# A change to a kernel

A Trainium2 kernel in raw Bass. Each change is traced through the code before it is run; then its result is given, and at the end why.

## The inputs

From the reference program:

~~~python
D_MODEL = 1024
BATCH = 1
SEQ = 256
DEPTH = 2
CHUNK = 64
N_MEM = 256
D_MIX = D_MODEL
D_GLA = D_MIX // 2
D_SGU = D_MIX - D_GLA
GLA_HEADS = 4
D_QK = D_GLA // 2
GLA_DK = D_QK // GLA_HEADS
GLA_DV = D_GLA // GLA_HEADS
GATE_RANK = 16
GATE_TEMP = 16.0
SGU_GROUPS = 4
SGU_BLOCK = 128
SGU_CH = D_SGU // SGU_GROUPS
XATTN_HEADS = 4
XATTN_DH = D_MODEL // XATTN_HEADS
N_EXPERTS = 16
N_EXPERT_GROUPS = 4
EXPERTS_PER_GROUP = N_EXPERTS // N_EXPERT_GROUPS
TOP_K = 2
D_EXPERT = D_MODEL // 2
DN_ALPHA = (2.0 * DEPTH) ** 0.25
DN_BETA = (8.0 * DEPTH) ** -0.25
LN_EPS = 1e-5
RMS_EPS = 1e-6
D_IN = 2 * D_QK + 2 * D_GLA + GATE_RANK + 2 * D_SGU
DEPTH_2 = 1
F32 = jnp.float32
EPS = 1e-6
PLE_DIM = 256
A_HEADS = 8
A_HEAD_DIM = 64
A_WIDTH = A_HEADS * A_HEAD_DIM
MOBA_BLOCK = 256
MOBA_TOPK = 3
MOBA_QCHUNK = 16
SSD_D_INNER = D_MODEL
SSD_HEAD_DIM = 64
SSD_HEADS = SSD_D_INNER // SSD_HEAD_DIM
SSD_GROUPS = 2
SSD_D_STATE = 128
SSD_CONV = 4
SSD_CHUNK = 256
MOE_GROUPS = 4
OFF_Q = 0
def setup_inputs(seed=0):
    out = dict(first_inputs(seed))
    for name, value in second_inputs(seed + 1).items():
        if name != "x":
            out[name + "_2"] = value
    return out
def setup_inputs(seed=0):
    import zlib
    import numpy as np
    out = dict(_drawn_inputs(seed))
    spreads = {}
    factors = {'d_skip_2': 5.133,
     'ssd_norm_g_2': 3.056,
     'ffn_norm_g_2': 2.682,
     'b_rg_2': 4.382,
     'b_re_2': 8.0,
     'final_norm_g_2': 2.857}
    for name, (base, spread) in spreads.items():
        noise = np.random.default_rng([zlib.crc32(name.encode()), seed]).standard_normal(out[name].shape)
        drawn = base * np.exp(spread * noise) if base else spread * noise
        out[name] = jnp.asarray(drawn.astype(out[name].dtype))
    for name, factor in factors.items():
        out[name] = (out[name] * factor).astype(out[name].dtype)
    return out
~~~

## The kernel

This version passes the check below. Parts that the changes do not touch are left out, as marked.

~~~python
from contextlib import ExitStack
import concourse.bass as bass
from concourse import mybir
F32 = mybir.dt.float32
F32R = mybir.dt.float32r
ACT = mybir.ActivationFunctionType
ALU = mybir.AluOpType
AX = mybir.AxisListType.X
P = 128
CHUNK_COLS = 2048
RAW = 4
UNIT = 1024
SPLIT = 6
SLOTS = 4
NEG = -1.0e30
class Counter:
    def __init__(self, eng, sem):
        self.eng, self.sem, self.n = eng, sem, 0
    def link(self, ins):
        self.n += 1
        ins.then_inc(self.sem, 1)
        self.eng.wait_ge(self.sem, self.n)
def build(nc, a, out):
    DEPTH, D = a["w_in"].shape[0], a["w_in"].shape[1]
    T = a["x"].shape[1]
    TT = T // P
    KC = D // P
    NE, FF = a["w_gate"].shape[1], a["w_gate"].shape[3]
    FC = FF // P
    DQK = a["w_a2"].shape[2]
    DGLA = a["gla_norm_g"].shape[1]
    RANK = a["w_a2"].shape[1]
    DSGU = a["sgu_ln_g"].shape[1]
    GH = 4
    DK, DV = DQK // GH, DGLA // GH
    LCH = 64
    SG = a["w_s"].shape[1]
    XH = 4
    XD = D // XH
    ALPHA = (2.0 * DEPTH) ** 0.25
    LN_EPS, RMS_EPS = 1e-5, 1e-6
    GATE_TEMP = 16.0
    AH, AD = 8, 64
    SH = a["a_log_2"].shape[1]
    SP = D // SH
    SGR = 2
    CONV = a["conv_w_2"].shape[1]
    CDIM = a["conv_w_2"].shape[2]
    CB = CDIM // P
    XB_BLOCKS = CDIM // 512
    PLE = a["p_2"].shape[3]
    PAIRS = GH // 2
    NCH = T // LCH
    O_Q, O_V, O_R, O_A = 0, 2 * DQK, 2 * DQK + DGLA, 2 * DQK + 2 * DGLA
    O_U = O_A + RANK
    O_VS = O_U + DSGU
    O_Q2, O_K2, O_V2, O_Z2, O_XB2 = 0, 512, 1024, 1536, 1536 + D
    O_DT2 = O_XB2 + CDIM
    O_GA2 = O_DT2 + SH
    O_GB2 = O_GA2 + D
    def cols(w, c0, j):
        return w.rearrange("(p c) n -> p c n", p=P)[:, 4 * j:4 * j + 4, c0:c0 + 512]
    def rows_pc(w, j):
        return w.rearrange("(p c) n -> p c n", p=P)[:, 2 * j:2 * j + 2, :]
    def rows_cp(w, j):
        return w.rearrange("(c p) n -> p c n", p=P)[:, 2 * j:2 * j + 2, :]
    stream = []
    n_units = 0
    last_of_job = {}
    plain_before = {}
    plain = 0
    lows_before = {}
    lows = 0
    job = {}
    turns = [0] * SLOTS
    next_slot = 0
    moe_at = []
    def plan_job(*names):
        nonlocal next_slot
        for name in names:
            job[name] = (next_slot, turns[next_slot])
            turns[next_slot] += 1
            next_slot = (next_slot + 1) % SLOTS
    def plan_dense(sources, *names):
        nonlocal n_units, plain, lows
        plan_job(*names)
        stream.extend(sources)
        for k in range(2 * len(sources)):
            plain_before[n_units] = plain
            lows_before[n_units] = lows
            lows += 1
            if k == 2 * len(sources) - 1:
                last_of_job[n_units] = names[-1]
            else:
                plain += 1
            n_units += 1
    T_SLOT, G_SLOT, U_SLOT, Y0_SLOT = 0, 1, 2, 3
    TURNS_PER_EXPERT = (2, 1, 1, 1)
    H_SLOT, Y_SLOT, SUM_SLOTS = 0, 1, (2, 3)
    OWN = P // 2
    PAIR = 2
    UNITS = 12
    POOLED = (7, 11)
    BY_DVE = UNITS - len(POOLED)
    def dve_lows(j):
        return j + 1 - sum(u <= j for u in POOLED)
    def plan_moe(gate, up, down):
        nonlocal n_units, plain, lows, next_slot
        moe_at.append((n_units, list(turns), plain, lows))
        stream.append(("experts", gate, up, down))
        n_units += UNITS * NE
        plain += (UNITS - 3) * NE
        lows += BY_DVE * NE
        for s in range(SLOTS):
            turns[s] += TURNS_PER_EXPERT[s] * NE
        next_slot = 0
    for l in range(DEPTH):
        L = f"{l}."
        plan_job(L + "xT0", L + "xT1")
        w = a["w_in"][l]
        for name, c0, small in (("qk", O_Q, ("aT", "z", "memT0", "memT1")), ("v", O_V, ("wsT", "decay", "qT")),
                                ("vs", O_VS, ("kv0", "kv1")), ("u", O_U, ("mix_sgu", "o0", "o1")), ("r", O_R, ())):
            plan_dense([cols(w, c0, j) for j in range(2)], L + name)
            if l == 0 and name == "qk":
                plan_job("colc")
            plan_job(*[L + s for s in small])
        plan_job(L + "yT0", L + "yT1")
        plan_dense([rows_pc(a["w_out"][l], j) for j in range(4)], L + "h0", L + "h1")
        for b in range(2):
            plan_dense([cols(a["wk_x"][l], 512 * b, j) for j in range(2)], L + f"k{b}a", L + f"k{b}b")
        plan_job(L + "x1T0", L + "x1T1")
        plan_dense([rows_pc(a["wv_x"][l], j) for j in range(4)], L + "xv0", L + "xv1")
        for b in range(2):
            plan_dense([cols(a["wq_x"][l], 512 * b, j) for j in range(2)], L + f"q{b}a", L + f"q{b}b")
        plan_job(L + "s0", L + "s1", L + "pT0", L + "pT1", L + "oT0", L + "oT1")
        plan_dense([rows_cp(a["wo_x"][l], j) for j in range(4)], L + "xh0", L + "xh1")
        plan_job(L + "x2T0", L + "x2T1", L + "routerT", L + "router", L + "pos")
        plan_moe(a["w_gate"][l], a["w_up"][l], a["w_down"][l])
    w = a["w_in_2"][0]
    plan_job("2.xT0", "2.xT1")
    HB = 4
    columns = {"q": O_Q2, "k": O_K2, "v": O_V2} | {f"xb{b}": O_XB2 + 512 * b for b in range(XB_BLOCKS)}
    columns |= {f"{g}{b}": c0 + 512 * b for g, c0 in (("z", O_Z2), ("ga", O_GA2), ("gb", O_GB2)) for b in range(2)}
    between = {"q": ("dtT", "dt"), "v": ("s0",), "xb0": ("pT0", "s1"), "xb1": ("oT0", "pT1", "s2"), "xb2": ("oT1", "pT2", "s3"),
               "z0": ("oT2", "pT3", "cs"), "z1": ("oT3", "csT", "cb", "xs0", "xs1"), "ga0": ("csb0",), "ga1": ("y0", "csb1"),
               "gb0": ("y1", "csb2"), "gb1": ("y2", "csb3")}
    for name, c0 in columns.items():
        jobs = ("a", "b") if name[0] in "qkx" else ("",)
        plan_dense([cols(w, c0, j) for j in range(2)], *[f"2.{name}{ab}" for ab in jobs])
        plan_job(*[f"2.{small}" for small in between.get(name, ())])
    plan_dense([rows_cp(a["w_out_a_2"][0], j) for j in range(2)], "2.ya0", "2.ya1")
    plan_job("2.y3")
    plan_job("2.uT0", "2.uT1")
    plan_dense([rows_pc(a["w_out_b_2"][0], j) for j in range(4)], "2.yb0", "2.yb1")
    plan_job("2.mT0", "2.mT1")
    plan_dense([rows_pc(a["w_out_2"][0], j) for j in range(4)], "2.h0", "2.h1")
    plan_job("2.x1T0", "2.x1T1", "2.routerT", "2.router", "2.pos")
    plan_moe(a["w_gate_2"][0], a["w_up_2"][0], a["w_down_2"][0])
    plan_job("2.pT")
    plan_dense([a["w_ple_proj_2"][0].rearrange("(p c) n -> p c n", p=P)], "2.pp0", "2.pp1")
    plan_job("2.x2T0", "2.x2T1")
    plan_dense([rows_pc(a["w_ple_gate_2"][0], j) for j in range(4)], "2.pg0", "2.pg1")
    N_UNITS = n_units
    with ExitStack() as ctx:
        def sb(name, shape, dt=F32):
            return ctx.enter_context(nc.sbuf_tensor(name, shape, dt))
        def sem(name):
            return ctx.enter_context(nc.semaphore(name))
        raw = sb("raw", [P, RAW, CHUNK_COLS])
        w_high = sb("w_high", [P, SPLIT, UNIT], F32R)
        w_low = sb("w_low", [P, SPLIT, UNIT], F32R)
        act_high = sb("act_high", [P, KC, T], F32R)
        act_low = sb("act_low", [P, KC, T], F32R)
        aux_high = sb("aux_high", [P, KC, T], F32R)
        aux_low = sb("aux_low", [P, KC, T], F32R)
        x = sb("x_res", [P, TT, D])
        W0, W1, W2, W3 = (sb(f"work{i}", [P, 2048]) for i in range(4))
        GA, GB = sb("gate_a", [P, 2048]), sb("gate_b", [P, 2048])
        XB = sb("xbc", [P, CB * T])
        norm_p = sb("norm_params", [P, 2, D])
        ident = sb("ident", [P, P])
        tri = sb("tri", [P, TT, T])
        dist = sb("dist", [P, P + T])
        later = sb("later", [P, P])
        half = sb("half", [P, 2])
        NARROW = DEPTH * RANK + 2 * NE + SH + 4
        nar_high = sb("nar_high", [P, KC, NARROW], F32R)
        nar_low = sb("nar_low", [P, KC, NARROW], F32R)
        colc = sb("colc", [P, (CONV + 1) * CB + DEPTH * SG])
        bias = sb("bias", [P, 16 + 20 + 3 * SH])
        st = sb("stats", [P, 812])
        hT = sb("hT", [P, FC, P], F32R)
        picked = sb("picked", [P, TT, PAIR, P], F32R)
        spread = sb("spread", [P, PAIR, T], F32R)
        slot_no = sb("slot_no", [P, OWN])
        csT = W2[0:SH, HB * 384:HB * 384 + T]
        ps = ctx.enter_context(nc.psum_tensor("ps", [P, 2 * SLOTS, 512], F32))
        loaded = [sem(f"loaded{i}") for i in range(RAW)]
        high_ready, low_ready, unit_used = sem("high_ready"), sem("low_ready"), sem("unit_used")
        filled = [sem(f"filled{i}") for i in range(SLOTS)]
        free = [sem(f"free{i}") for i in range(SLOTS)]
        names = """ident_ready x_loaded small_loaded narrow_loaded norm_loaded mixp_loaded mem_loaded rows_loaded p_loaded
            consts_ready pool_low narrow_high narrow_ready act_chain dve_chain pool_chain turned_high normed
            soft_ready kdec_ready osq_ready vnorm_ready ymix_ready
            smax_ready exp_ready p_ready router_max router_exp moe_added
            conv_done xbc_ready dt_soft dt_ready e_ready m_ready u_ready usq_ready m2_ready
            arg_ready arg_exp stored picks_ready routed tok_high tok_low""".split()
        S = {n: sem(n) for n in names}
        (picks_made, xh_filled, xl_filled, xh_packed, xl_packed, own_used, gu_copied, hidden_filled, silu_done, hidden_done,
         hidden_high, hidden_low, spread_filled, spread_copied, gates_copied, y_high_done, y_low_done, sums_done, sum_copied) = (
            [sem(f"{n}{m}") for m in range(DEPTH + 1)] for n in
            """picks_made xh_filled xl_filled xh_packed xl_packed own_used gu_copied hidden_filled silu_done hidden_done
            hidden_high hidden_low spread_filled spread_copied gates_copied y_high_done y_low_done sums_done sum_copied""".split())
        def slot_ps(name):
            s = job[name][0]
            return ps[:, 2 * s:2 * s + 2, :].rearrange("p b n -> p (b n)")
        def slot_banks(name):
            s = job[name][0]
            return ps[:, 2 * s:2 * s + 2, :]
        def wait_full(eng, name):
            slot, turn = job[name]
            eng.wait_ge(filled[slot], turn + 1)
        def wait_released(eng, name):
            slot, turn = job[name]
            eng.wait_ge(free[slot], turn + 1)
        def frees(ins, name):
            ins.then_inc(free[job[name][0]], 1)
        def wait_unit_used(eng, n):
            if n in last_of_job:
                wait_full(eng, last_of_job[n])
            else:
                eng.wait_ge(unit_used, plain_before[n] + 1)
        def wait_expert_unit(eng, m, p, k, j):
            _, at, before, _ = moe_at[m]
            if j % 4 != 3:
                per = UNITS - 3
                eng.wait_ge(unit_used, per * PAIR * p + (before + per * k + 3 * (j // 4) + j % 4 + 1))
            elif j == 3:
                eng.wait_ge(filled[G_SLOT], PAIR * p + (at[G_SLOT] + k + 1))
            elif j == 7:
                eng.wait_ge(filled[U_SLOT], PAIR * p + (at[U_SLOT] + k + 1))
            else:
                eng.wait_ge(filled[T_SLOT], 2 * PAIR * p + (at[T_SLOT] + 2 * k + 2))
        def wait_own_unit(eng, m, p, k, j):
            eng.wait_ge(own_used[m], UNITS * PAIR * p + (UNITS * k + j + 1))
        def wait_expert_low(eng, m, p, k, j):
            if j in POOLED:
                n = len(POOLED)
                eng.wait_ge(S["pool_low"], n * PAIR * p + (n * (NE * m + 1 + k) + POOLED.index(j) + 1))
            else:
                eng.wait_ge(low_ready, BY_DVE * PAIR * p + (moe_at[m][3] + BY_DVE * k + dve_lows(j)))
        def raw_unit(u):
            return raw[:, u // 2 % RAW, UNIT * (u % 2):UNIT * (u % 2) + UNIT]
        def split_unit(u):
            return w_high[:, u % SPLIT, :], w_low[:, u % SPLIT, :]
        N_A = [l * RANK for l in range(DEPTH)]
        N_R = DEPTH * RANK
        N_DT = N_R + NE
        N_RE = N_DT + SH
        nar_raw = W3[:, 0:KC * NARROW].rearrange("p (c n) -> p c n", c=KC)
        b_router = bias[:, 0:16]
        b_re = bias[:, 16:36]
        dt_bias = bias[:, 36:36 + SH]
        neg_a = bias[:, 36 + SH:36 + 2 * SH]
        d_skip = bias[:, 36 + 2 * SH:36 + 3 * SH]
        rows_raw = W2[0:colc.shape[1], 0:P]
        conv_w = [colc[:, k * CB:(k + 1) * CB] for k in range(CONV)]
        conv_b = colc[:, CONV * CB:(CONV + 1) * CB]
        b_s = [colc[:, (CONV + 1) * CB + l * SG:(CONV + 1) * CB + (l + 1) * SG] for l in range(DEPTH)]
        qk = W0[:, 0:1024].rearrange("p (t n) -> p t n", t=TT)
        v_gla = W0[:, 1024:2048].rearrange("p (t n) -> p t n", t=TT)
        silu_r = W1[:, 0:1024].rearrange("p (t n) -> p t n", t=TT)
        gelu_u = W1[:, 1024:2048].rearrange("p (t n) -> p t n", t=TT)
        gelu_v = W2[:, 0:1024].rearrange("p (t n) -> p t n", t=TT)
        log_a = W2[:, 1024:1536].rearrange("p (t n) -> p t n", t=TT)
        k_dec = W2[:, 1536:2048].rearrange("p (t n) -> p t n", t=TT)
        ymix = W3[:].rearrange("p (t n) -> p t n", t=TT)
        state = GA[:, 0:1024].rearrange("p (a c n) -> p a c n", a=PAIRS, c=NCH)
        soft = GA[:, 1024:1536].rearrange("p (t n) -> p t n", t=TT)
        aT = GA[0:RANK + 1, 1600:1600 + T]
        qT_gla = GB[:, 0:512].rearrange("p (a t) -> p a t", a=PAIRS)
        wsT = GB[:, 512:1024].rearrange("p (g t) -> p g t", g=SG)
        ws_raw = GB[:, 1024:1536].rearrange("p (g t) -> p g t", g=SG)
# ... lines 284 to 339 left out
        PADW = T + CONV - 1
# ... lines 341 to 352 left out
        def bcast(vec, n):
            return vec.rearrange("(a n) -> a n", a=1).to_broadcast([P, n])
# ... lines 355 to 362 left out
        def _(sp):
# ... lines 364 to 375 left out
            for src in stream:
# ... lines 377 to 381 left out
                with sp.Fori(0, NE // PAIR) as p:
                    for k in range(PAIR):
                        for j in range(6):
# ... lines 385 to 388 left out
                            u = 2 * (last % 6) + 1
                            wait_expert_low(sp, m, p, last // 6, u + 1 if u + 2 in POOLED else u)
                            at = n + 6 * k + j
                            dst = raw[:, at % RAW, :].rearrange("p (c n) -> p c n", c=c)
# ... lines 393 to 400 left out
        def _(pool):
# ... lines 402 to 412 left out
            def load_small():
                nconv = CONV * CB
                pool.dma_start(rows_raw[0:nconv], a["conv_w_2"][0].rearrange("k (b p) -> (k b) p", p=P)).then_inc(S["rows_loaded"], 16)
                pool.dma_start(rows_raw[nconv:nconv + CB], a["conv_b_2"][0].rearrange("(b p) -> b p", p=P)).then_inc(S["rows_loaded"], 16)
                pool.dma_start(rows_raw[nconv + CB:nconv + CB + DEPTH * SG], a["b_s"].rearrange("l g p -> (l g) p")).then_inc(S["rows_loaded"], 16)
                for dst, vec in ((b_router, a["b_router"]), (b_re[:, 0:NE], a["b_re_2"][0]), (b_re[:, NE:NE + 4], a["b_rg_2"][0]),
                               (dt_bias, a["dt_bias_2"][0]), (neg_a, a["a_log_2"][0]), (d_skip, a["d_skip_2"][0])):
                    pool.dma_start(dst, bcast(vec, vec.shape[0])).then_inc(S["small_loaded"], 16)
            def load_mix_params(l):
                for dst, vec in ((gn_g, a["gla_norm_g"]), (sln_g, a["sgu_ln_g"]), (sln_b, a["sgu_ln_b"])):
                    pool.dma_start(dst, bcast(vec[l], 512)).then_inc(S["mixp_loaded"], 16)
                pool.dma_start(w_a2[0:RANK], a["w_a2"][l]).then_inc(S["mixp_loaded"], 16)
                pool.dma_start(w_a2[RANK:RANK + 1], a["b_a"][l].rearrange("(a n) -> a n", a=1)).then_inc(S["mixp_loaded"], 16)
                pool.dma_start(ws_raw, a["w_s"][l].rearrange("g t s -> t g s")).then_inc(S["mixp_loaded"], 16)
            def load_norm(k):
                if k:
                    pool.wait_ge(S["normed"], TT * k)
                g, b = norms[k]
                pool.dma_start(norm_p[:, 0, :], bcast(g, D)).then_inc(S["norm_loaded"], 16)
                if b is not None:
                    pool.dma_start(norm_p[:, 1, :], bcast(b, D)).then_inc(S["norm_loaded"], 16)
            def expert_lows(m):
                with pool.Fori(0, NE // PAIR) as p:
                    for j in [UNITS * k + j for k in range(PAIR) for j in POOLED]:
                        u = moe_at[m][0] + j
                        pool.wait_ge(high_ready, UNITS * PAIR * p + (u + 1))
                        nc.gpsimd.tensor_tensor(split_unit(u)[1], raw_unit(u), split_unit(u)[0].bitcast(F32), ALU.subtract).then_inc(S["pool_low"], 1)
            def load_layer(l):
                pool.dma_start(mem_tok, a["mem"][0].rearrange("(t p) n -> p t n", p=P)).then_inc(S["mem_loaded"], 16)
                load_mix_params(l)
# ... lines 443 to 458 left out
            nc.gpsimd.memset(st[:], 0.0).then_inc(S["consts_ready"], 1)
            pool.sem_inc(S["pool_low"], len(POOLED))
            load_norm(0)
            for l in range(DEPTH):
# ... lines 463 to 476 left out
        def _(pe):
            n = 0
            def begin(name):
                slot, turn = job[name]
                if turn:
                    pe.wait_ge(free[slot], turn)
            def full(ins, name):
                ins.then_inc(filled[job[name][0]], 1)
            def three(out, hl_l, hl_r, first, last):
                (lh, ll), (rh, rl) = hl_l, hl_r
                pe.matmul(out, lh, rh, start=first, stop=False)
                pe.matmul(out, lh, rl, start=False, stop=False)
                return pe.matmul(out, ll, rh, start=False, stop=last)
            def unit_ready(n):
                pe.wait_ge(low_ready, lows_before[n] + 1)
            def weights(n, lo, hi):
                return w_high[:, n % SPLIT, lo:hi], w_low[:, n % SPLIT, lo:hi]
            def operand(pair, c, lo, hi):
                return pair[0][:, c, lo:hi], pair[1][:, c, lo:hi]
            MAIN, AUX = (act_high, act_low), (aux_high, aux_low)
# ... lines 497 to 553 left out
            def turn(src, name, width):
                C = width // P
                begin(name)
                dst = slot_ps(name).rearrange("p (c t) -> p c t", t=T)
                for c in range(C):
                    for t in range(TT):
                        i = pe.transpose(dst[:, c, t * P:t * P + P], src[:, t, c::C], ident[:])
                full(i, name)
            def narrow_turned(name, c0, width):
                begin(name)
                for c in range(KC):
                    i = three(slot_ps(name)[0:width, 0:T], (nar_high[:, c, c0:c0 + width], nar_low[:, c, c0:c0 + width]),
                              operand(MAIN, c, 0, T), c == 0, c == KC - 1)
                full(i, name)
            def narrow(name, c0, width):
                narrow_turned(name + "T", c0, width)
                begin(name)
                wait_released(pe, name + "T")
                for t in range(TT):
                    i = pe.transpose(slot_ps(name)[:, t * width:t * width + width], narT[0:width, t * P:t * P + P], ident[0:width, 0:width])
                full(i, name)
            def experts(m):
                nonlocal n
                pe.wait_ge(S["routed"], m + 1)
                with pe.If(pe.value_load(crowded[0:1, 0:1], min_val=0, max_val=1) == 0):
                    experts_own(m)
                with pe.Else():
                    experts_all(m)
                n = moe_at[m][0] + UNITS * NE
            def experts_all(m):
                n0, at, _, _ = moe_at[m]
                G, U, TS, Y0 = (ps[:, 2 * s:2 * s + 2, :] for s in (G_SLOT, U_SLOT, T_SLOT, Y0_SLOT))
                with pe.Fori(0, NE // PAIR) as p:
                    for e_of_pair in range(PAIR):
                        for part, (slot, dst) in enumerate(((G_SLOT, G), (U_SLOT, U))):
                            pe.wait_ge(free[slot], PAIR * p + (e_of_pair + at[slot]))
                            for j in range(4):
                                k = 4 * part + j
                                wait_expert_low(pe, m, p, e_of_pair, k)
                                for c in range(2):
# ... lines 594 to 616 left out
            def experts_own(m):
                n0, at, _, _ = moe_at[m]
                HS, YS = (ps[:, 2 * s:2 * s + 2, :] for s in (H_SLOT, Y_SLOT))
                SUMS = [ps[:, 2 * s:2 * s + 2, :] for s in SUM_SLOTS]
                flat = lambda b: b.rearrange("p b n -> p (b n)")
                def gather(dst, part, signal):
                    for c in range(KC):
                        for t in range(TT):
                            i = pe.matmul(flat(dst)[:, c * PAIR * OWN:(c + 1) * PAIR * OWN], x_tok[part][:, t, c::KC], picked[:, t, :, 0:OWN],
                                          start=(t == 0), stop=(t == TT - 1))
                    i.then_inc(signal, 1)
                def gate_up(p, k):
                    for part in range(2):
                        for j in range(4):
                            u = n0 + 4 * part + j
                            wait_expert_low(pe, m, p, k, 4 * part + j)
                            for c in range(2):
                                for half_w in range(2):
                                    i = pe.matmul(HS[:, part, :], act_high[:, 2 * j + c, k % PAIR * P:k % PAIR * P + P],
                                                  weights(u, 512 * c, 512 * c + 512)[half_w], start=(j + c + half_w == 0), stop=(j + c + half_w == 5))
                            i.then_inc(own_used[m], 1)
                def hidden_turned(e):
                    for part in range(2):
                        pe.wait_ge(gu_copied[m], 2 * e + (part + 1))
                        for f in range(FC):
                            at_f = (part * FC + f) * OWN
                            i = pe.matmul(HS[:, 0, at_f:at_f + OWN], gu_own[:, part * FF + f:(part + 1) * FF:FC], twice, start=True, stop=True)
                    i.then_inc(hidden_filled[m], 1)
                def slots_turned():
                    for k in range(PAIR):
                        for t in range(TT):
                            pe.transpose(HS[:, 1, k * T + t * P:k * T + t * P + P], picked[:, t, k, :].bitcast(F32), ident[:])
                    for k in range(PAIR):
                        for t in range(TT):
                            i = pe.matmul(YS[:, 0, k * NE:k * NE + NE], picked[:, t, k, :].bitcast(F32), gates[:, t, :], start=(t == 0), stop=(t == TT - 1))
                    i.then_inc(spread_filled[m], 1)
# ... lines 653 to 723 left out
            def operand_ready(*names):
                for name in names:
                    wait_released(pe, name)
            pe.wait_ge(S["ident_ready"], 1)
            pe.wait_ge(S["x_loaded"], 16)
            for l in range(DEPTH):
                L = f"{l}."
# ... lines 731 to 843 left out
            def scores(k):
                begin(f"2.s{k}")
                for t in range(TT):
                    for par in range(2):
                        rows = slice(AD * par, AD * par + AD)
                        at = slice(0, P) if t == 0 else slice(P, P + T)
                        i = pe.matmul(slot_banks(f"2.s{k}")[:, par, at], q2T[rows, k, t * P:t * P + P], k2T[rows, k, 0:P * (t + 1)], start=True, stop=True)
                full(i, f"2.s{k}")
# ... lines 852 to 861 left out
            def values_mixed(k):
                begin(f"2.oT{k}")
                wait_released(pe, f"2.pT{k}")
                for par in range(2):
                    cols_h = slice((2 * k + par) * AD, (2 * k + par + 1) * AD)
                    dst = slot_banks(f"2.oT{k}")[AD * par:AD * par + AD, 0, :]
                    pe.matmul(dst[:, 0:T], v2[:, 0, cols_h], p2T[:, par, 0:T], start=True, stop=False)
                    i = pe.matmul(dst[:, P:T], v2[:, 1, cols_h], p2T[:, par, T:T + P], start=False, stop=True)
                full(i, f"2.oT{k}")
            def cumulative():
                begin("2.cs")
                pe.wait_ge(S["dt_ready"], 1)
                for t in range(TT):
                    for b in range(t + 1):
                        i = pe.matmul(slot_ps("2.cs")[:, t * SH:t * SH + SH], tri[:, b, t * P:t * P + P], da[:, b, :], start=(b == 0), stop=(b == t))
                full(i, "2.cs")
            def sources():
                begin("2.csT")
                wait_released(pe, "2.cs")
                for t in range(TT):
                    i = pe.transpose(slot_ps("2.csT")[0:SH, t * P:t * P + P], cs[:, t, :], ident[:])
                full(i, "2.csT")
                begin("2.cb")
                pe.wait_ge(S["xbc_ready"], XB_BLOCKS)
                for g in range(SGR):
                    dst = slot_banks("2.cb")[:, g, :]
                    bT, cT = xbcT[:, D // P + g, :], xbcT[:, D // P + SGR + g, :]
                    pe.matmul(dst[:, 0:T], bT[:, 0:P], cT, start=True, stop=True)
                    i = pe.matmul(dst[:, T:T + P], bT[:, P:T], cT[:, P:T], start=True, stop=True)
                full(i, "2.cb")
                for t in range(TT):
                    begin(f"2.xs{t}")
                    for b in range(D // P):
                        i = pe.transpose(slot_ps(f"2.xs{t}")[:, b * P:b * P + P], xbcT[:, b, t * P:t * P + P], ident[:])
                    full(i, f"2.xs{t}")
            def decays(k):
                wait_released(pe, "2.csT")
                begin(f"2.csb{k}")
                for h in range(HB):
                    sel = ident[0:SH, HB * k + h:HB * k + h + 1].to_broadcast([SH, P])
                    i = pe.matmul(slot_ps(f"2.csb{k}")[:, h * T:h * T + T], sel, csT, start=True, stop=True)
                full(i, f"2.csb{k}")
            def scanned(k):
                begin(f"2.y{k}")
                pe.wait_ge(S["m_ready"], k + 1)
                operand_ready("2.xs0", "2.xs1")
                for h in range(HB):
                    hh = HB * k + h
                    for t in range(TT):
                        dst = slot_banks(f"2.y{k}")[:, t, h * SP:h * SP + SP]
                        if t == 0:
                            i = pe.matmul(dst, decay2[:, h, 0:P], xdt[:, 0, hh * SP:hh * SP + SP], start=True, stop=True)
                        else:
                            pe.matmul(dst, decay2[:, h, P:T], xdt[:, 0, hh * SP:hh * SP + SP], start=True, stop=False)
                            i = pe.matmul(dst, decay2[:, h, T:T + P], xdt[:, 1, hh * SP:hh * SP + SP], start=False, stop=True)
                full(i, f"2.y{k}")
            dense_turned("2.q")
            narrow("2.dt", N_DT, SH)
            dense_turned("2.k")
            dense_cols("2.v")
            operand_ready("2.qa", "2.qb", "2.ka", "2.kb", "2.v")
            scores(0)
            dense_turned("2.xb0")
            weights_turned(0)
            scores(1)
            for b in (1, 2):
                dense_turned(f"2.xb{b}")
                values_mixed(b - 1)
                weights_turned(b)
                scores(b + 1)
            dense_cols("2.z0")
            values_mixed(2)
            weights_turned(3)
            cumulative()
            dense_cols("2.z1")
            values_mixed(3)
            sources()
            dense_cols("2.ga0")
            decays(0)
            for k, name in enumerate(("2.ga1", "2.gb0", "2.gb1")):
                dense_cols(name)
                scanned(k)
                decays(k + 1)
            operand_ready(*[f"2.oT{k}" for k in range(AH // 2)])
            dense_rows(("2.ya0", "2.ya1"), 2, AUX)
            scanned(3)
            turn_tiles(zs, ("2.uT0", "2.uT1"), S["normed"], TT * (3 * DEPTH + 1))
            operand_ready("2.uT0", "2.uT1")
            dense_rows(("2.yb0", "2.yb1"), 4, AUX)
            turn_tiles(ga, ("2.mT0", "2.mT1"), S["m2_ready"])
            operand_ready("2.mT0", "2.mT1")
            dense_rows(("2.h0", "2.h1"), 4)
            turn_tiles(h_tok, ("2.x1T0", "2.x1T1"), S["normed"], TT * (3 * DEPTH + 2))
            operand_ready("2.x1T0", "2.x1T1")
            narrow("2.router", N_RE, NE + 4)
            places("2.pos", DEPTH)
            experts(DEPTH)
            pe.wait_ge(S["p_loaded"], 16)
            turn(p_tok, "2.pT", PLE)
            operand_ready("2.pT")
            dense_rows(("2.pp0", "2.pp1"), 1, AUX)
            turn_tiles(x, ("2.x2T0", "2.x2T1"), S["moe_added"])
            operand_ready("2.x2T0", "2.x2T1")
            dense_rows(("2.pg0", "2.pg1"), 4)
            assert n == N_UNITS
        @block.scalar
        def _(act):
            chain = Counter(act, S["act_chain"])
            n = 0
            A = nc.scalar.activation
            def split(count):
                nonlocal n
                for _ in range(count):
                    if n < N_UNITS:
                        c = n // 2
                        act.wait_ge(loaded[c % RAW], 16 * (c // RAW + 1))
                        if n >= SPLIT:
                            wait_unit_used(act, n - SPLIT)
                        A(split_unit(n)[0], raw_unit(n), ACT.Copy).then_inc(high_ready, 1)
                    n += 1
            def turned_high(dst, names, width=4):
                for k, name in enumerate(names):
                    wait_full(act, name)
                    src = slot_ps(name)[:, 0:width * T].rearrange("p (c t) -> p c t", t=T)
                    A(dst[:, width * k:width * k + width, :], src, ACT.Copy).then_inc(S["turned_high"], 1)
            def tiles_high(dst, names):
                for t, name in enumerate(names):
                    wait_full(act, name)
                    A(dst[:, :, t * P:t * P + P], slot_ps(name).rearrange("p (c s) -> p c s", s=P), ACT.Copy).then_inc(S["turned_high"], 1)
            def narrow_copied(name, width):
                wait_full(act, name + "T")
                frees(A(narT[0:width], slot_ps(name + "T")[0:width, 0:T], ACT.Copy), name + "T")
            def read_out(name, dst, func=ACT.Copy, scale=1.0, width=512):
                wait_full(act, name)
                frees(A(dst, slot_banks(name)[:, :, 0:width], func, scale=scale), name)
            def experts(m):
                nonlocal n
                act.wait_ge(S["routed"], m + 1)
                with act.If(act.value_load(crowded[0:1, 0:1], min_val=0, max_val=1) == 0):
                    experts_own(m)
                with act.Else():
                    experts_all(m)
                n = moe_at[m][0] + UNITS * NE + SPLIT
            def high(m, p, k, j, wait_used):
                u = moe_at[m][0] + UNITS * k + j + SPLIT
                c = u // 2
                per_pair = UNITS // 2 * PAIR // RAW
                act.wait_ge(loaded[c % RAW], 16 * per_pair * p + 16 * (c // RAW + 1))
                wait_used(act, m, p, k, j)
                A(split_unit(u)[0], raw_unit(u), ACT.Copy).then_inc(high_ready, 1)
            def experts_all(m):
                n0, at, _, _ = moe_at[m]
                G, TS = ps[:, 2 * G_SLOT:2 * G_SLOT + 2, :], ps[:, 2 * T_SLOT:2 * T_SLOT + 2, :]
                with act.Fori(0, NE // PAIR) as p:
                    for k in range(PAIR):
                        for j in range(3):
                            high(m, p, k, j, wait_expert_unit)
                        act.wait_ge(filled[G_SLOT], PAIR * p + (k + (at[G_SLOT] + 1)))
                        act.wait_ge(free[U_SLOT], PAIR * p + (k + at[U_SLOT]))
                        A(silu_g, G, ACT.Silu).then_inc(free[G_SLOT], 1)
                        for j in range(3, 8):
                            high(m, p, k, j, wait_expert_unit)
                        act.wait_ge(filled[T_SLOT], 2 * PAIR * p + (2 * k + (at[T_SLOT] + 1)))
                        A(aux_high[:, 0:FC, :], TS.rearrange("p b n -> p (b n)").rearrange("p (c t) -> p c t", t=T),
                          ACT.Copy).then_inc(S["turned_high"], 1)
                        for j in range(8, UNITS):
                            high(m, p, k, j, wait_expert_unit)
            def experts_own(m):
                HS, YS = (ps[:, 2 * s:2 * s + 2, :] for s in (H_SLOT, Y_SLOT))
                flat = lambda b: b.rearrange("p b n -> p (b n)")
                def packed(p):
                    act.wait_ge(xh_filled[m], p + 1)
                    A(x_own[:, :, :, 0, :], flat(YS).rearrange("p (c k s) -> p c k s", c=KC, k=PAIR), ACT.Copy).then_inc(xh_packed[m], 1)
                    act.wait_ge(xl_filled[m], p + 1)
                    A(x_own[:, :, :, 1, :], flat(HS).rearrange("p (c k s) -> p c k s", c=KC, k=PAIR), ACT.Copy).then_inc(xl_packed[m], 1)
                def highs(p, k, j0, j1):
                    for j in range(j0, j1):
                        high(m, p, k, j, wait_own_unit)
                def gate_up(p, k):
                    for part in range(2):
                        highs(p, k, 3 * part, 3 * part + 3)
                        wait_own_unit(act, m, p, k, 4 * part + 3)
                        A(gu_own[:, part * FF:part * FF + FF], HS[:, part, :], ACT.Copy).then_inc(gu_copied[m], 1)
                    highs(p, k, 6, 7)
                def hidden(e):
                    act.wait_ge(hidden_filled[m], e + 1)
                    A(siluT, HS[:, 0, 0:FC * OWN], ACT.Silu).then_inc(silu_done[m], 1)
                    act.wait_ge(hidden_done[m], e + 1)
                    A(hT[:, :, 0:OWN], hidT.rearrange("p (c s) -> p c s", c=FC), ACT.Copy).then_inc(hidden_high[m], 1)
                def output(p, k):
                    highs(p, k, 7, 11)
                    wait_own_unit(act, m, p, k, 11)
                    A(y_high, flat(YS), ACT.Copy, scale=slot_gate[:, k:k + 1]).then_inc(y_high_done[m], 1)
                    highs(p, k, 11, 12)
                def places_turned(p):
                    act.wait_ge(spread_filled[m], p + 1)
                    A(spread[:], HS[:, 1, :].rearrange("p (k t) -> p k t", k=PAIR), ACT.Copy).then_inc(spread_copied[m], 1)
                def pair(p, ahead):
                    output(p, 0)
                    gate_up(p, 1)
                    hidden(2 * p + 1)
                    if ahead:
                        packed(p + 1)
                    output(p, 1)
                    if ahead:
                        gate_up(p, 2)
                        hidden(2 * p + 2)
                        places_turned(p + 1)
                packed(0)
                gate_up(0, 0)
                hidden(0)
                places_turned(0)
                with act.Fori(0, NE // PAIR - 1) as p:
                    pair(p, True)
                pair(NE // PAIR - 1, False)
                act.wait_ge(sums_done[m], 1)
                A(y_acc[:, 0, :], flat(ps[:, 2 * SUM_SLOTS[0]:2 * SUM_SLOTS[0] + 2, :]), ACT.Copy).then_inc(sum_copied[m], 1)
                act.sem_inc(S["turned_high"], NE)
            def tokens_high(src):
                A(x_tok[0], src, ACT.Copy).then_inc(S["tok_high"], 1)
            split(SPLIT)
            for l in range(DEPTH):
                L = f"{l}."
                tiles_high(act_high, (L + "xT0", L + "xT1"))
                split(3)
                if l == 0:
                    act.wait_ge(S["narrow_loaded"], 16 * (DEPTH + 4))
                    A(nar_high[:], nar_raw, ACT.Copy).then_inc(S["narrow_high"], 1)
                split(1)
                read_out(L + "qk", qk)
                wait_full(act, L + "aT")
                frees(A(aT[0:RANK], slot_ps(L + "aT")[0:RANK, 0:T], ACT.Copy), L + "aT")
                wait_full(act, L + "z")
                chain.link(A(soft, slot_ps(L + "z")[:, 0:TT * DQK].rearrange("p (t n) -> p t n", t=TT), ACT.Abs))
                chain.link(A(soft, soft, ACT.Exp, scale=-1.0))
                A(soft, soft, ACT.Ln, bias=1.0).then_inc(S["soft_ready"], 1)
                tiles_high(aux_high, (L + "memT0", L + "memT1"))
                split(4)
                read_out(L + "v", v_gla)
                wait_full(act, L + "decay")
                A(soft, slot_banks(L + "decay")[:, 0, :].rearrange("p (t n) -> p t n", t=TT), ACT.Exp, scale=1.0 / GATE_TEMP)
                frees(A(chunk_decay, slot_banks(L + "decay")[:, 1, 0:PAIRS * NCH].rearrange("p (a c) -> p a c", a=PAIRS),
                        ACT.Exp, scale=1.0 / GATE_TEMP), L + "decay")
                wait_full(act, L + "qT")
                frees(A(qT_gla, slot_ps(L + "qT")[:, 0:PAIRS * T].rearrange("p (a t) -> p a t", a=PAIRS), ACT.Copy,
                        scale=float(DK) ** -0.5), L + "qT")
                split(4)
                read_out(L + "vs", gelu_v, ACT.Gelu_apprx_tanh)
                split(4)
                read_out(L + "u", gelu_u, ACT.Gelu_apprx_tanh)
                for t in range(TT):
                    wait_full(act, L + f"o{t}")
                    A(osq[:, t], slot_banks(L + f"o{t}")[:, :, 0:PAIRS * P], ACT.Square).then_inc(S["osq_ready"], 1)
                split(4)
                read_out(L + "r", silu_r, ACT.Silu)
                tiles_high(act_high, (L + "yT0", L + "yT1"))
                split(8)
                for b in range(2):
                    split(4)
                    for k, ab in enumerate("ab"):
                        f = 4 * b + 2 * k
                        read_out(L + f"k{b}{ab}", kT[:, f:f + 2, :], width=T)
                tiles_high(act_high, (L + "x1T0", L + "x1T1"))
                split(8)
                for t in range(TT):
                    read_out(L + f"xv{t}", xv[:, t, :].rearrange("p (b n) -> p b n", b=2))
                for b in range(2):
                    split(4)
                    for k, ab in enumerate("ab"):
                        f = 4 * b + 2 * k
                        read_out(L + f"q{b}{ab}", qT[:, f:f + 2, :], width=T)
                for t in range(TT):
                    act.wait_ge(S["smax_ready"], TT * l + t + 1)
                    for h in range(XH):
                        i = A(prob[:, t, h, :], slot_ps(L + f"s{t}")[:, h * T:h * T + T], ACT.Exp, bias=neg_max[:, t, h:h + 1],
                              scale=float(XD) ** -0.5, accum_out=p_sum[:, t, h:h + 1])
                    frees(i, L + f"s{t}")
                for t in range(TT):
                    wait_full(act, L + f"pT{t}")
                    frees(A(pT[:, :, :, t * P:t * P + P], slot_ps(L + f"pT{t}").rearrange("p (h b t) -> p h b t", h=XH, b=TT),
                            ACT.Copy), L + f"pT{t}")
                turned_high(act_high, (L + "oT0", L + "oT1"))
                split(8)
                tiles_high(act_high, (L + "x2T0", L + "x2T1"))
                tokens_high(x[:])
                narrow_copied(L + "router", NE)
                act.wait_ge(S["router_max"], l + 1)
                A(probs, probs, ACT.Exp).then_inc(S["router_exp"], 1)
                experts(l)
            tiles_high(act_high, ("2.xT0", "2.xT1"))
            def conv_silu(b):
                act.wait_ge(S["conv_done"], b + 1)
                for f in range(4):
                    c = 4 * b + f
                    i = A(xbcT[:, c, :], xbcT[:, c, :], ACT.Silu, bias=conv_b[:, c:c + 1])
                i.then_inc(S["xbc_ready"], 1)
            def exponentials(k):
                act.wait_ge(S["smax_ready"], TT * DEPTH + k + 1)
                pk = p2[k % 2]
                for t, at in enumerate((slice(0, P), slice(P, P + T))):
                    for par in range(2):
                        i = A(pk[:, par, at], pk[:, par, at], ACT.Exp, bias=neg_max2[:, t, par:par + 1], accum_out=p_sum2[:, t, par:par + 1])
                i.then_inc(S["exp_ready"], 1)
            def copied(k):
                read_out(f"2.pT{k}", p2T, width=P + T)
            def mixed_high(k):
                turned_high(aux_high[:, k:k + 1, :], (f"2.oT{k}",), 1)
            def decay_factors(k):
                wait_released(act, f"2.csb{k}")
                A(decay2, decay2, ACT.Exp).then_inc(S["e_ready"], 1)
            def columns_turned(name, dst, scale=1.0):
                for k, ab in enumerate("ab"):
                    read_out(f"2.{name}{ab}", dst[:, 2 * k:2 * k + 2, :], scale=scale, width=T)
            split(4)
            columns_turned("q", q2T, float(AD) ** -0.5)
            narrow_copied("2.dt", SH)
            split(4)
            columns_turned("k", k2T)
            act.wait_ge(S["small_loaded"], 96)
            wait_released(act, "2.dt")
            chain.link(A(dt_soft, dt_in, ACT.Abs))
            chain.link(A(dt_soft, dt_soft, ACT.Exp, scale=-1.0))
            A(neg_a, neg_a, ACT.Exp)
            A(dt_soft, dt_soft, ACT.Ln, bias=1.0).then_inc(S["dt_soft"], 1)
            split(4)
            read_out("2.v", v2)
            act.wait_ge(S["normed"], TT * (3 * DEPTH + 1))
            for b in range(XB_BLOCKS):
                exponentials(b)
                split(4)
                if b >= 2:
                    act.wait_ge(S["conv_done"], b - 1)
                columns_turned(f"xb{b}", pad[b % 2][:, :, CONV - 1:PADW])
                if b:
                    conv_silu(b - 1)
                    mixed_high(b - 1)
                copied(b)
            exponentials(3)
            split(4)
            read_out("2.z0", zs[:, :, 0:512], ACT.Silu)
            conv_silu(XB_BLOCKS - 1)
            mixed_high(2)
            copied(3)
            split(4)
            read_out("2.z1", zs[:, :, 512:1024], ACT.Silu)
            mixed_high(3)
            for k, (name, dst, b) in enumerate((("ga0", ga, 0), ("ga1", ga, 1), ("gb0", gb, 0), ("gb1", gb, 1))):
                split(4)
                read_out(f"2.{name}", dst[:, :, 512 * b:512 * b + 512], ACT.Sigmoid)
                decay_factors(k)
            split(4)
            act.wait_ge(S["u_ready"], 1)
            for t in range(TT):
                for g in range(SGR):
                    i = A(usq[:, t, g * 512:g * 512 + 512], zs[:, t, g * 512:g * 512 + 512], ACT.Square, accum_out=u_ms[:, t, g:g + 1])
            i.then_inc(S["usq_ready"], 1)
            tiles_high(aux_high, ("2.uT0", "2.uT1"))
            split(8)
            tiles_high(act_high, ("2.mT0", "2.mT1"))
            split(8)
            tiles_high(act_high, ("2.x1T0", "2.x1T1"))
            tokens_high(h_tok)
            narrow_copied("2.router", NE + 4)
            act.wait_ge(S["router_max"], DEPTH + 1)
# ... lines 1226 to 1238 left out
        def _(dve):
            V = nc.vector
# ... lines 1241 to 1244 left out
            def split(count):
                nonlocal n
                for _ in range(count):
                    if n < N_UNITS:
                        dve.wait_ge(high_ready, n + 1)
                        V.tensor_tensor(split_unit(n)[1], raw_unit(n), split_unit(n)[0].bitcast(F32), ALU.subtract).then_inc(low_ready, 1)
                    n += 1
            def turned_low(low, high, names, width=4):
                nonlocal turned
                for k, name in enumerate(names):
                    turned += 1
                    dve.wait_ge(S["turned_high"], turned)
                    src = slot_ps(name)[:, 0:width * T].rearrange("p (c t) -> p c t", t=T)
                    frees(V.tensor_tensor(low[:, width * k:width * k + width, :], src,
                                          high[:, width * k:width * k + width, :].bitcast(F32), ALU.subtract), name)
            def tiles_low(low, high, names):
                nonlocal turned
                for t, name in enumerate(names):
                    turned += 1
                    dve.wait_ge(S["turned_high"], turned)
                    at = slice(t * P, t * P + P)
                    frees(V.tensor_tensor(low[:, :, at], slot_ps(name).rearrange("p (c s) -> p c s", s=P),
                                          high[:, :, at].bitcast(F32), ALU.subtract), name)
# ... lines 1268 to 1302 left out
            def add_branch(names, dst, scale):
                for t, name in enumerate(names):
                    wait_full(dve, name)
                    i = V.scalar_tensor_tensor(dst[:, t, :], x[:, t, :], scale, slot_ps(name), ALU.mult, ALU.add)
                    frees(i, name)
                    wait_released(dve, name)
# ... lines 1309 to 1318 left out
            def first_best(score):
                link(V.tensor_reduce(g_max, score, AX, ALU.max))
                link(V.tensor_tensor(g_eq, score, g_max.to_broadcast([P, TT, 4]), ALU.is_ge))
                for g in range(1, 4):
                    link(V.tensor_tensor(g_seen[:, :, g:g + 1], g_seen[:, :, g - 1:g], g_eq[:, :, g - 1:g], ALU.max))
                link(V.tensor_tensor(g_first, g_eq, g_seen, ALU.is_gt))
            def normalised(weight):
                link(V.tensor_reduce(r_sum, weight, AX, ALU.add))
                link(V.reciprocal(r_inv, r_sum))
# ... lines 1328 to 1388 left out
            def tokens_low(src, scale, m):
                dve.wait_ge(S["tok_high"], m + 1)
                V.tensor_tensor(x_tok[1], src, x_tok[0].bitcast(F32), ALU.subtract).then_inc(S["tok_low"], 1)
                link(V.tensor_scalar(y_acc, x[:], scale, None, ALU.mult))
# ... lines 1393 to 1401 left out
            def low(m, p, k, j):
                if j + SPLIT in POOLED:
                    return
                u = moe_at[m][0] + UNITS * k + j + SPLIT
                dve.wait_ge(high_ready, UNITS * PAIR * p + (u + 1))
                V.tensor_tensor(split_unit(u)[1], raw_unit(u), split_unit(u)[0].bitcast(F32), ALU.subtract).then_inc(low_ready, 1)
# ... lines 1408 to 1432 left out
            def experts_own(m):
                HS, YS = (ps[:, 2 * s:2 * s + 2, :] for s in (H_SLOT, Y_SLOT))
                flat_banks = lambda b: b.rearrange("p b n -> p (b n)")
                def choose(p):
                    at_p = slot_at[:, :, PAIR * p:PAIR * p + PAIR] if isinstance(p, int) else slot_at[:, :, bass.ds(PAIR * p, PAIR)]
                    for t in range(TT):
                        for half_p in range(2):
                            i = V.tensor_tensor(picked[:, t, :, half_p * OWN:half_p * OWN + OWN], slot_no[:].unsqueeze(1).to_broadcast([P, PAIR, OWN]),
                                                at_p[:, t, :].unsqueeze(2).to_broadcast([P, PAIR, OWN]), ALU.is_equal)
                    i.then_inc(picks_made[m], 1)
                def product(e):
                    dve.wait_ge(silu_done[m], e + 1)
                    V.tensor_tensor(hidT, siluT, HS[:, 0, FC * OWN:2 * FC * OWN], ALU.mult).then_inc(hidden_done[m], 1)
                def hidden(e):
                    dve.wait_ge(hidden_high[m], e + 1)
                    V.tensor_tensor(hT[:, :, OWN:P], hidT.rearrange("p (c s) -> p c s", c=FC), hT[:, :, 0:OWN].bitcast(F32),
                                    ALU.subtract).then_inc(hidden_low[m], 1)
                def output(e, k):
                    dve.wait_ge(y_high_done[m], e + 1)
                    V.scalar_tensor_tensor(y_low, flat_banks(YS), slot_gate[:, k:k + 1], y_high.bitcast(F32), ALU.mult, ALU.subtract).then_inc(y_low_done[m], 1)
                def slot_gates(p):
                    dve.wait_ge(spread_filled[m], p + 1)
                    for k in range(PAIR):
                        of_slot = YS[:, 0, k * NE:k * NE + NE]
                        e = PAIR * p + k
                        i = V.tensor_copy(slot_gate[:, k:k + 1], of_slot[:, e:e + 1] if isinstance(p, int) else of_slot[:, bass.ds(e, 1)])
                    i.then_inc(gates_copied[m], 1)
                def splits(p, k, j0, j1):
                    for j in range(j0, j1):
                        low(m, p, k, j)
# ... lines 1463 to 1500 left out
            for l in range(DEPTH):
                L = f"{l}."
# ... lines 1503 to 1649 left out
            def normalised_weights(k):
                pk = p2[k % 2]
                dve.wait_ge(S["exp_ready"], k + 1)
                link(V.reciprocal(p_inv2, p_sum2))
                for t in range(TT):
                    for par in range(2):
                        i = V.tensor_scalar(pk[:, par, spans[t]], pk[:, par, spans[t]], p_inv2[:, t, par:par + 1], None, ALU.mult)
                i.then_inc(S["p_ready"], 1)
            def mixed_low(k):
                turned_low(aux_low[:, k:k + 1, :], aux_high[:, k:k + 1, :], (f"2.oT{k}",), 1)
            def decay_logs(k):
                wait_full(dve, f"2.csb{k}")
                for h in range(HB):
                    hh = HB * k + h
                    src = slot_ps(f"2.csb{k}")[:, h * T:h * T + T]
                    V.tensor_scalar(decay2[:, h, 0:T], src, cs[:, 0, hh:hh + 1], 0.0, ALU.subtract, ALU.min)
                    i = V.tensor_scalar(decay2[:, h, T:T + P], src[:, P:T], cs[:, 1, hh:hh + 1], 0.0, ALU.subtract, ALU.min)
                frees(i, f"2.csb{k}")
            def decay_weights(k):
                dve.wait_ge(S["e_ready"], k + 1)
                g = HB * k // (SH // SGR)
                V.tensor_tensor(decay2, decay2, cbT[:, g, :].unsqueeze(1).to_broadcast([P, HB, T + P]), ALU.mult).then_inc(S["m_ready"], 1)
            def scan_added(k):
                wait_full(dve, f"2.y{k}")
                at = slice(HB * SP * k, HB * SP * (k + 1))
                frees(V.tensor_tensor(xs[:, :, at], xs[:, :, at], slot_banks(f"2.y{k}")[:, :, 0:HB * SP], ALU.add), f"2.y{k}")
# ... lines 1676 to 1775 left out
def kernel(**inputs):
# ... lines 1777 to 1781 left out
    for name, value in inputs.items():
        value = np.ascontiguousarray(value)
        arrays[f"in_{name}"] = value
        args[name] = nc.dram_tensor(f"in_{name}", value.shape, mybir.dt.from_np(value.dtype), kind="ExternalInput").ap()
    shape = inputs["x"].shape
    out = nc.dram_tensor("out", shape, F32, kind="ExternalOutput").ap()
# ... lines 1788 to 1790 left out
~~~

## The check

Each version is built for the chip and then run in the instruction-level simulator with its race detector on. The run must end, and the outputs must be finite and agree with the reference within bounds. A version can fail by a data race, a semaphore race, a deadlock, NaN or inf, wrong values, a read of memory that it has not written, or a refusal by the build. The simulator fills memory that was never written with NaN and refuses most reads of bytes that still belong to an earlier tile.

## Change 1, to the kernel above

~~~diff
--- before.py
+++ after.py
@@ -100,7 +100,7 @@
     OWN = P // 2
     PAIR = 2
     UNITS = 12
-    POOLED = (7, 11)
+    POOLED = (7, 9, 11)
     BY_DVE = UNITS - len(POOLED)
     def dve_lows(j):
         return j + 1 - sum(u <= j for u in POOLED)
~~~

### Trace

1. The diff has one hunk: `POOLED = (7, 11)` becomes `(7, 9, 11)`. It alters `BY_DVE` (10 to 9), `dve_lows`, the `lows` total in `plan_moe`, the thresholds in `wait_expert_low`, the start value of `pool_low`, the loop in `expert_lows`, the skip in DVE's `low`, and the argument that SP passes to `wait_expert_low`. Memory touched: `raw` (4 chunks of two units), `w_high` and `w_low` (6 slots each).

2. Does exactly one engine compute each low part? DVE's `low` returns when `j + SPLIT in POOLED`, so j = 1, 3, 5, which are units 7, 9, 11. j = 6..11 gives 12..17, never pooled, and those are the next expert's units 0..5. Pool's list for a pair is 7, 9, 11, 19, 21, 23. Every unit has one writer.

3. Do the `pool_low` counts agree? The start is `pool.sem_inc(S["pool_low"], len(POOLED))`, now 3. For m=0, p=0, k=0, unit 9, the wait is 3*(0+1+0)+1+1 = 5, reached after Pool finishes 7 and 9. For p=7, k=1, unit 11: 3*2*7 + 3*2 + 3 = 51 = 3 + 48. For m=1 the base is 3*17 = 51. These close.

4. Do the `low_ready` counts agree? Expert 0: `dve_lows(8)` = 9-1 = 8, `dve_lows(10)` = 11-2 = 9 = `BY_DVE`. Per MoE block, 9*16 is added both to the plan and by DVE. Dense units use `lows_before`, built from the same total. These close.

5. Is Pool's write of `w_low` for unit 9 ordered after PE's reads of unit 3 in the same slot? Pool waits `high_ready` of unit 9. ACT makes that high only after `wait_used(act, m, p, k, 3)`, so PE is done with unit 3. This closes. The operands are SBUF tensors like unit 7's, so GPSIMD may take them.

6. SP refills `raw`. It waits with `u = 2 * (last % 6) + 1` and `wait_expert_low(sp, m, p, last // 6, u + 1 if u + 2 in POOLED else u)`. The assignment of `last` is left out; its use shows it numbers the chunk being replaced, which holds units u-1 and u.
Before the change, by chunk:
- (4,5): u=5, 7 is pooled, waits on DVE unit 6.
- (6,7): u=7, 9 is not pooled, waits on Pool unit 7. Unit 6 was covered by the preceding wait.
- (8,9): u=9, 11 is pooled, waits on DVE unit 10.
- (10,11): waits on Pool unit 11.

7. After the change:
- (4,5): DVE unit 6, unchanged.
- (6,7): u=7, u+2 = 9 is now pooled, so SP waits on unit 8. 8 is not pooled, so the wait is `low_ready`. Pool's unit 7 is no longer awaited.
- (8,9): u=9, SP waits on unit 10 through `low_ready`. Pool's unit 9 is not awaited.
- (10,11): Pool unit 11, which comes after the two unguarded refills have been issued.

8. Could DVE's low of unit 8 imply Pool's low of unit 7 by another route? DVE waits only `high_ready` for unit 8 in `low`. ACT's `high` for unit 8 waits its `loaded` semaphore and `wait_own_unit` for unit 2. PE marks unit 2 after the lows of units 0..2; the newest Pool result behind that belongs to the previous expert. Pool's read of `raw_unit(7)` starts after `high_ready` for unit 7 and signals only `pool_low`. PE consumes that at unit 7, long after unit 2. Likewise unit 10's high waits on unit 4's use, not on unit 9's low. The Trainium skill describes the engines as independent processors synchronised only by semaphores, so DVE's progress says nothing of Pool's.

9. By numbers, expert 0, p=0: SP refills chunk (6,7) when `low_ready` reaches base + 8, while `pool_low` may still be 3. The DMA then writes bytes that Pool's unit 7 subtract reads. The skill also rates two-input elementwise work on GPSIMD about half as fast as on VectorE, so Pool may well be the later one. The branch `experts_all` uses the same SP and Pool loops and is equally exposed. Some SP lines around the wait are left out; the printed ones hold no other `pool_low` wait.

10. Do the new waits deadlock? Replacing chunk 3 needs unit 8 (chunk 4), and replacing chunk 4 needs unit 10 (chunk 5); both are loaded already. At block entry with last = -3 the wait is base - 9 + 8 = base - 1, and with last = -2 it is base; those dense lows need only loaded chunks. No cycle appears.

11. Weighing: counts, slots and liveness agree. The rule `u + 2 in POOLED` displaces the Pool wait when pooled units are two apart, leaving Pool's reads of units 7 and 9 unordered against SP's DMA writes to `raw`. It is met in the first expert loop on every schedule as a missing order; wrong values would be only a possible consequence. The forecast is a data race.

Verdict before the run: it fails with a data race (chance of passing: 4 in 100).

### Result

The version failed with a data race.

~~~text
RaceCondition: Single-core race (core 0)
WRITE(raw) without proper synchronization with prior op READ(raw) which is Pool instruction #51, but this WRITE is only synchronized with Pool instructions through #44. The current op is SDMA packets on HWDGE queue of SP (qSPDynamicHW) engines 0,1,2,3,4,5,6,7,8,9,10,11,12,13,14,15 (#38 on engine 0).
Prior Instruction I-572 :  PL TensorTensor wait:S[high_ready]>=R[Pool_tmp_569] out=[dt.float32r@w_low_set+1024:[[6144, 128], [1, 1024]]] in=[dt.float32@raw_set+3072:[[8192, 128], [1, 1024]], dt.float32@w_high_set+1024:[[6144, 128], [1, 1024]]] op=AluOpType.subtract  update:S[pool_low]++1
Current Instruction I-165 :  SP DMACopy out=[dt.float32@raw_set+2048:[[8192, 128], [1, 2048]], R64[SP_bcreg0_lo:SP_bcreg0_hi]] in=[dt.float32@in_w_gate_set:R[SP_tmp_163][[4096, 128], [1, 2048]], R64[SP_bcreg0_lo:SP_bcreg0_hi]] queue=qSPDynamicHW mode=Copy oob_is_err=True cce_op=AluOpType.bypass single_packet=False ant_dge_precooked=True  update:S[loaded1]+=16
  Fi
~~~

## Trying a fix

Steps 7 and 9 found it: I-572 reads raw+3072, unit 7, and I-165 refills loaded1's chunk (6,7) while synchronized with Pool only through #44. A repair must await Pool's unit u and DVE's u-1, also for units 9 and 11; SP's wait line serves all three.

~~~diff
--- before.py
+++ after.py
@@ -388,5 +388,7 @@
                             last = 6 * k + j - RAW
                             u = 2 * (last % 6) + 1
-                            wait_expert_low(sp, m, p, last // 6, u + 1 if u + 2 in POOLED else u)
+                            wait_expert_low(sp, m, p, last // 6, u)
+                            if u in POOLED:
+                                wait_expert_low(sp, m, p, last // 6, u - 1)
                             at = n + 6 * k + j
                             dst = raw[:, at % RAW, :].rearrange("p (c n) -> p c n", c=c)
~~~

Each refill now awaits its odd unit, and a pooled chunk also its even unit on low_ready, so both readers are ordered before the DMA. All awaited units lie in chunks already loaded. At block entry the largest dense threshold is the base, which covers the last dense unit, and the Pool counts are already met. The remaining risk is a left-out dense refill after the block that does not await Pool's unit 9. Chance of passing: 83 in 100.

The patched version passed the check.

The patch cures the fault: each refill with a pooled odd unit now awaits `pool_low` for it and `low_ready` for its even partner, and all three pooled units stay. The run confirms this, but not on a chip. It gives up no part of the change; the cost is one more wait for each pooled chunk. No other printed place needs mending. The test `u in POOLED` would still miss a pooled even unit whose odd partner is left to DVE.

## Why change 1 failed

The case `u + 1` in SP's wait assumes that DVE makes unit u's low part, so that a later DVE low covers it; before the change that held wherever the case was taken, and pooled units had a direct `pool_low` wait. The Trainium skill's architecture page says engines run in parallel and are ordered only by semaphores. A chip has the same unordered overwrite, and a late Pool read would give wrong low parts (not run).

The trace in hindsight. The forecast was right. Steps 6 and 7 decide it and hold. Step 8 closes the indirect routes: unit 8's high waits only for its load and for the use of unit 2. Recounted: `dve_lows(8)` is 8, `dve_lows(10)` is 9, `pool_low` for unit 9 is 5, and it ends the first block at 51. The result settles the doubt in step 9 about left-out SP lines: no hidden wait orders this pair. Step 6 inferred the meaning of `last`, whose assignment is left out of the kernel above; the context of the patch prints it, `last = 6 * k + j - RAW`, and it bears the inference out. The unit 9 race is not in the message; the patched version awaits that unit too, so no run tested it alone.

To carry over. When work on a shared buffer moves to another engine, recheck each refill wait that stands in for it by a later unit's signal: that signal covers the earlier unit only while the same engine produces both in order, or while some other wait orders the earlier unit's work before the signal.
